# A change to a kernel

A Trainium2 kernel in Tile. Each change is traced through the code before it is run; then its result is given, and at the end why.

## The inputs

From the reference program:

~~~python
D_MODEL = 1024
BATCH = 1
SEQ = 256
DEPTH = 2
F32 = jnp.float32
GRID_W = 64
CTX_LEN = 256
EPS = 1e-6
LRU_WIDTH = D_MODEL // 2
LRU_BLOCKS = 8
LRU_BLOCK = LRU_WIDTH // LRU_BLOCKS
LRU_C = 8.0
CONV_W = 4
CONV_PAD = (2, 1)
GLA_HEADS = 4
GLA_DK = 64
GLA_DV = 128
GLA_KEY = GLA_HEADS * GLA_DK
GLA_VAL = GLA_HEADS * GLA_DV
GLA_RANK = 16
GLA_TAU = 16.0
GLA_CHUNK = 64
MIX_WIDTH = LRU_WIDTH + GLA_VAL
EVEN_SPLITS = (LRU_WIDTH, LRU_WIDTH, GLA_KEY, GLA_KEY, GLA_VAL, GLA_VAL, GLA_RANK, GLA_RANK)
EVEN_IN = sum(EVEN_SPLITS)
ATT_HEADS = 8
KV_HEADS = 2
Q_PER_KV = ATT_HEADS // KV_HEADS
HEAD_DIM = 128
ROPE_THETA = 10000.0
Q_BLOCK = 128
QKV_SPLITS = (ATT_HEADS * HEAD_DIM, KV_HEADS * HEAD_DIM, KV_HEADS * HEAD_DIM)
QKV_WIDTH = sum(QKV_SPLITS)
N_GROUPS = 4
EXPERTS_PER_GROUP = 4
N_EXPERTS = N_GROUPS * EXPERTS_PER_GROUP
EXPERT_HIDDEN = 512
TOP_K = 2
kernel_name = "hybrid_rglru_gla_gqa_hmoe_dit"
~~~

The reference program's inputs, by name, type and shape:

~~~text
x: float32 [1, 256, 1024]
c: float32 [1, 1024]
ctx: float32 [1, 256, 1024]
c_ctx: float32 [1024]
norm1: float32 [2, 1024]
norm2: float32 [2, 1024]
w_ada: float32 [2, 1024, 6144]
b_ada: float32 [2, 6144]
ev_w_in: float32 [1, 1024, 2592]
ev_conv_w: float32 [1, 4, 512]
ev_conv_b: float32 [1, 512]
ev_lru_wa: float32 [1, 2, 8, 64, 64]
ev_lru_ba: float32 [1, 2, 512]
ev_lru_wi: float32 [1, 2, 8, 64, 64]
ev_lru_bi: float32 [1, 2, 512]
ev_lru_lam: float32 [1, 2, 512]
ev_gla_wg: float32 [1, 2, 16, 256]
ev_gla_bg: float32 [1, 2, 256]
ev_gla_norm: float32 [1, 128]
ev_w_out: float32 [1, 1024, 1024]
od_w_qkv: float32 [1, 1024, 1536]
od_q_norm: float32 [1, 128]
od_k_norm: float32 [1, 128]
od_w_o: float32 [1, 1024, 1024]
moe_wg: float32 [2, 1024, 4]
moe_bg: float32 [2, 4]
moe_we: float32 [2, 1024, 16]
moe_be: float32 [2, 16]
moe_w1: float32 [2, 16, 1024, 512]
moe_w3: float32 [2, 16, 1024, 512]
moe_w2: float32 [2, 16, 512, 1024]
~~~

## The kernel

This version passes the check below. Parts that the changes do not touch are left out, as marked.

~~~python
from contextlib import ExitStack
import numpy as np
import concourse.bass as bass
import concourse.tile as tile
from concourse import mybir
from concourse._compat import with_exitstack
from concourse.masks import make_identity
F32 = mybir.dt.float32
F32R = mybir.dt.float32r
BF16 = mybir.dt.bfloat16
I32 = mybir.dt.int32
AF = mybir.ActivationFunctionType
# ... lines 13 to 16 left out
P = 128
D = 1024
KD = D // P
NTOK = 512
EPS = 1e-6
NE = 16
FAR = 16384.0
HEADS = 4
# ... lines 25 to 34 stand in the diff
    nc = tc.nc
    act, dve, pool, pe, sp = nc.scalar, nc.vector, nc.gpsimd, nc.tensor, nc.sync
    const = ctx.enter_context(tc.tile_pool(name="const", bufs=1))
    rt = ctx.enter_context(tc.tile_pool(name="rt", bufs=1))
    raw_p = ctx.enter_context(tc.tile_pool(name="raw", bufs=N_RAW))
    split_p = ctx.enter_context(tc.tile_pool(name="split", bufs=N_SPLIT))
    acc_p = ctx.enter_context(tc.tile_pool(name="acc", bufs=N_ACC, space=PSUM))
    aux_p = ctx.enter_context(tc.tile_pool(name="aux", bufs=3, space=PSUM))
    ada_p = ctx.enter_context(tc.tile_pool(name="ada", bufs=1, space=PSUM))
    dram = ctx.enter_context(tc.tile_pool(name="dram", bufs=1, space=DRAM))
# ... lines 45 to 48 left out
        return acc_p.tile([P, 512], F32, tag="acc", name="acc")
    def aux():
        return aux_p.tile([P, 512], F32, tag="aux", name="aux")
    order, where = [], {}
    slots = [(raw_p, "raw")] * N_RAW
    def plan(key, src):
        where[key] = len(order)
        order.append((key, src))
# ... lines 57 to 59 left out
    def ada_src(l, j, k):
        return I["w_ada"][l].rearrange("(p k) n -> p k n", k=KD)[:, k, j * 2048:(j + 1) * 2048]
    loaded = {}
    state = {"next": 0, "turn": 0}
    def feed(key):
        i = where[key]
        while state["next"] < min(len(order), i + len(slots)):
            k, src = order[state["next"]]
            pl, tag = slots[state["turn"] % len(slots)]
            r = pl.tile([P, 2048], F32, tag=tag, name="raw")
            sp.dma_start(r, src)
# ... lines 71 to 83 left out
    for b in range(2):
        for h in (1, 0):
            plan(("w_out", b, h), I["w_out"][b, :, h * 2048:(h + 1) * 2048])
            for _ in range(min(ADA_PER, len(ada_left))):
                plan(("ada", *ada_left[0]), ada_src(*ada_left.pop(0)))
    for a in ada_left:
        plan(("ada", *a), ada_src(*a))
    def w13(n, l, e, h):
        w = I[("w1", "w3")[n]][l, e].rearrange("(p k) n -> p (k n)", k=KD)
        plan((n, l, e, h), w[:, h * 2048:(h + 1) * 2048])
    def w2_(l, e, h):
        w = I["w2"][l, e].rearrange("(p k) n -> p (k n)", k=4)
# ... lines 96 to 104 left out
    for b in (2, 0, 1):
        plan_unit("w_qkv", I["w_qkv"], b)
    for b in range(2):
        plan_unit("w_o", I["w_o"], b)
# ... lines 109 to 115 left out
                w2_(1, e + o, h)
    ident = const.tile([P, P], F32, name="ident")
    make_identity(nc, ident)
    cv = const.tile([P, KD, 2], F32, name="cv")
    sp.dma_start(cv, I["cvec"])
    n1c = const.tile([P, 2, KD], F32, name="n1c")
# ... lines 122 to 136 stand in the diff
        v = const.tile([P, n], F32, tag="rs_v", name="rs_v", bufs=4)
        t = const.tile([P, n], F32, tag="rs_t", name="rs_t", bufs=4)
        dve.tensor_scalar(v, ssum, scale, EPS, op0=ALU.mult, op1=ALU.add)
        pool.tensor_tensor(dst, v, half_neg[:, 0:n], op=ALU.pow)
        dve.tensor_tensor(t, dst, dst, op=ALU.mult)
        dve.scalar_tensor_tensor(t, t, -0.5, v, op0=ALU.mult, op1=ALU.mult)
        dve.scalar_tensor_tensor(dst, t, 1.5, dst, op0=ALU.add, op1=ALU.mult)
    ada_ps = {}
    def ada_step(l, j, k):
        if k == 0:
            ada_ps["ps"] = ada_p.tile([P, 512], F32, tag="ada", name="ada")
# ... lines 148 to 154 stand in the diff
    ada_todo = [(l, j, k) for l in range(2) for j in range(3) for k in range(KD)]
    def ada_go(n):
        for _ in range(min(n, len(ada_todo))):
            ada_step(*ada_todo.pop(0))
    def ada_cols(l):
        ps = aux()
        for q in range(4):
            pe.transpose(ps[:, q * P:(q + 1) * P], mod[:, q * P:(q + 1) * P], ident)
        v = ps.rearrange("p (q c r) -> p q c r", q=4, c=4)
        r0 = 6 * l
        A1 = const.tile([P, KD, 2], F32, name=f"A1{l}")
        B1 = const.tile([P, KD, 2], F32, name=f"B1{l}")
        for h in range(2):
            n = n1c[:, l, 4 * h:4 * h + 4].unsqueeze(2).to_broadcast([P, 4, 2])
            dve.scalar_tensor_tensor(A1[:, 4 * h:4 * h + 4, :], v[:, :, 2 + h, r0:r0 + 2], 1.0, n,
# ... lines 170 to 185 stand in the diff
        dve.scalar_tensor_tensor(n2, mod, 1.0, n2, op0=ALU.add, op1=ALU.mult)
        return n2
    def split(src, on_act=True):
        hi = split_p.tile([P, 1024], F32R, tag="hi", name="whi")
        lo = split_p.tile([P, 1024], F32R, tag="lo", name="wlo")
        with tc.high_priority():
            if on_act:
                act.activation(hi, src, AF.Copy)
            else:
                dve.tensor_copy(hi, src)
            dve.tensor_tensor(lo, src, hi.bitcast(F32), op=ALU.subtract)
        return hi, lo
    def mm3(ps, a, b, first, last):
        pe.matmul(ps, a[0], b[0], start=first, stop=False)
        pe.matmul(ps, a[0], b[1], start=False, stop=False)
        pe.matmul(ps, a[1], b[0], start=False, stop=last)
    def unit_cols(name, b, hT, done, tokens_still, tiles=range(4), halves=(0, 1), after=None, on_act=True):
        hh, hl = hT
        pss = {m: acc() for m in tiles}
        for n, h in enumerate(halves):
            raw = feed((name, b, h))
            for q in range(2):
                wh, wl = split(raw[:, q * 1024:(q + 1) * 1024], on_act)
                for m in tiles:
                    for kk in range(2):
                        k = 4 * h + 2 * q + kk
                        first, last = n + q + kk == 0, n + q + kk == 3
                        tok = slice(m * P, (m + 1) * P)
                        if tokens_still:
                            w = [x[:, kk * 512:(kk + 1) * 512] for x in (wh, wl)]
                            mm3(pss[m], (hh[:, k, tok], hl[:, k, tok]), w, first, last)
                        else:
                            w = [x[:, kk * 512 + m * P:kk * 512 + (m + 1) * P] for x in (wh, wl)]
                            mm3(pss[m], w, (hh[:, k, :], hl[:, k, :]), first, last)
                    if n + q == 2:
                        done(m, pss[m])
# ... lines 222 to 228 stand in the diff
        hlo = hp.tile([P, KD, NTOK], F32R, tag="hlo", name="hlo")
        for t in range(4):
            jk = split_p.tile([P, D], F32R, tag="hi", name="jk")
            act.activation(jk, xres[:, t, :], AF.Square, accum_out=ss[:, t:t + 1])
            rsqrt(rs[:, t:t + 1], ss[:, t:t + 1], 1, 1.0 / D)
        xn = []
        for t in range(4):
            x = xres[:, t, :] if l == 0 else hp.tile([P, D], F32, tag="x4", name=f"xn{t}", bufs=4)
            dve.tensor_scalar(x, xres[:, t, :], rs[:, t:t + 1], None, op0=ALU.mult)
            xn.append(x)
        xts = []
        for k in range(KD):
# ... lines 241 to 247 stand in the diff
            ada_go(KD)
        A1, B1 = ada_cols(l)
        for k, xt in enumerate(xts):
            for i, sl in ((1, slice(0, 256)), (0, slice(256, 512))):
                dve.tensor_scalar(xt[:, sl], xt[:, sl], A1[:, k, i:i + 1], B1[:, k, i:i + 1],
                                  op0=ALU.mult, op1=ALU.add)
            act.activation(hhi[:, k, :], xt, AF.Copy)
            dve.tensor_tensor(hlo[:, k, :], xt, hhi[:, k, :].bitcast(F32), op=ALU.subtract)
        return hhi, hlo
# ... lines 257 to 263 left out
    def load_router():
        sp.dma_start(rwt, I["rw"])
        sp.dma_start(rbt, I["rb"])
        sp.dma_start(summer, I["summer"])
        sp.dma_start(pri, I["pri"])
        sp.dma_start(iota, I["iota"])
        sp.dma_start(tid, I["tid"])
        pool.memset(tri, 1.0)
        pool.affine_select(tri[:, 0, :], tri[:, 0, :], pattern=[[1, P]], compare_op=ALU.is_gt, fill=0.0,
                           base=0, channel_multiplier=-1)
    h2d = {l: dram.tile([(4, 2)[l] * P, D], F32, name=f"h2d{l}") for l in range(2)}
# ... lines 275 to 281 stand in the diff
            return rt.tile([P, NT, *shape], F32, tag=name, name=name)
        n2 = scale2(tmp, l)
        A2, B2 = {}, {}
        pl = aux()
# ... lines 286 to 293 stand in the diff
            x = xres[:, t0 + t, :]
            ss, rs = (rt.tile([P, 1], F32, tag=f"r2{n}{t}", name="r2") for n in range(2))
            jk = split_p.tile([P, D], F32R, tag="hi", name="jk")
            act.activation(jk, x, AF.Square, accum_out=ss)
            rsqrt(rs, ss, 1, 1.0 / D)
            h2 = h2_of(t)
            R.h2.append(h2)
            hv = h2.rearrange("q (k p) -> q p k", k=KD)
            for n in range(2):
                a = tmp("xa2")
                dve.scalar_tensor_tensor(a, x[:, n * 512:(n + 1) * 512], rs, A2[i][n], op0=ALU.mult, op1=ALU.mult)
                dve.tensor_tensor(hv[:, n * 64:(n + 1) * 64, :], a.rearrange("q (p k) -> q p k", k=KD),
                                  B2[i][n].rearrange("q (p k) -> q p k", k=KD), op=ALU.add)
            if l == 0:
                sp.dma_start(h2d[l][t * P:(t + 1) * P, :], h2)
            for hf in range(2):
                ps = aux()
                for kk in range(4):
                    k = 4 * hf + kk
                    pe.transpose(ps[:, kk * P:(kk + 1) * P], h2[:, k * P:(k + 1) * P], ident)
                hT = tmp("h2T")
                act.activation(hT, ps, AF.Copy)
                for kk in range(4):
                    pe.matmul(pl[32 * kk:32 * kk + 32, t * P:(t + 1) * P], rwt[:, l, 4 * hf + kk, :],
                              hT[:, kk * P:(kk + 1) * P], start=(hf == 0), stop=(hf == 1))
        ls = tmp("ls")
        act.activation(ls[:, 0:NTK], pl[:, 0:NTK], AF.Copy)
        pt = aux()
        for t in range(NT):
            pe.matmul(pt[:, t * 32:(t + 1) * 32], ls[:, t * P:(t + 1) * P], summer, start=True, stop=True)
        lg = st("lg", 20)
        dve.tensor_tensor(lg, pt[:, 0:NT * 32].rearrange("p (t e) -> p t e", t=NT)[:, :, 0:20],
                          rbt[:, l:l + 1, :].to_broadcast([P, NT, 20]), op=ALU.add)
        pri3 = pri.unsqueeze(1).to_broadcast([P, NT, 4])
# ... lines 328 to 346 left out
        e2 = st("e2", 4)
# ... lines 348 to 374 left out
        R.cnt = rt.tile([P, 1], I32, tag="cnti", name="cnti")
        dve.tensor_reduce(cnt, pp[:, 64:64 + NE], axis=AX.X, op=ALU.max)
        dve.tensor_copy(R.cnt, cnt)
        def prepare():
# ... lines 379 to 381 left out
            for k in range(2):
# ... lines 383 to 385 left out
                row = rt.tile([P, NT], F32, tag=f"dst{k}", name=f"dst{k}")
# ... lines 387 to 406 left out
        R.M, R.pos, R.wq, R.prepare, R.tables = M, pos, wq, prepare, tables
# ... lines 408 to 417 left out
    def spare(l, wk, d4, e, jx, jw):
# ... lines 419 to 427 left out
        for hf in range(2):
            ps = aux()
            for kk in range(4):
                k = 4 * hf + kk
                pe.transpose(ps[:, kk * P:(kk + 1) * P], xg[:, k * P:(k + 1) * P], ident)
            act.activation(xT[:, hf * 512:(hf + 1) * 512], ps, AF.Copy)
        he = wk.tile([P, 4, P], F32, tag="he", name="hev")
        for m in range(4):
            ps = aux()
            for n, w in enumerate((I["w1"], I["w3"])):
                wt = d4("wv")
                src = w[l, bass.ds(e, 1)].rearrange("o (p k) n -> (o p) k n", k=KD)
                sp.dma_start(wt.rearrange("p (k n) -> p k n", k=KD), src[:, :, m * P:(m + 1) * P])
# ... lines 441 to 443 left out
            sl = wk.tile([P, 512], F32, tag="sl", name="slv")
            act.activation(sl[:, 0:P], ps[:, 0:P], AF.Silu)
            dve.tensor_tensor(he[:, m, :], sl[:, 0:P], ps[:, P:2 * P], op=ALU.mult)
        ps = aux()
        for k in range(4):
            pe.transpose(ps[:, k * P:(k + 1) * P], he[:, k, :], ident)
        hT = wk.tile([P, 512], F32, tag="sl", name="hTv")
        act.activation(hT, ps, AF.Copy)
        y = d4("yv")
        for m in range(4):
            wt = d4("wv")
            src = I["w2"][l, bass.ds(e, 1)].rearrange("o (k p) n -> (o p) k n", p=P)
            sp.dma_start(wt.rearrange("p (k n) -> p k n", k=4), src[:, :, m * 256:(m + 1) * 256])
            ps = aux()
            for k in range(4):
                pe.matmul(ps[:, 0:256], hT[:, k * P:(k + 1) * P], wt[:, k * 256:(k + 1) * 256],
                          start=(k == 0), stop=(k == 3))
            act.activation(y[:, m * 256:(m + 1) * 256], ps[:, 0:256], AF.Copy, scale=cw)
        scatter(l, ci[:, 1:2], y)
    for t in range(4):
        src = I["ctx"] if t < 2 else I["x"]
        sp.dma_start(xres[:, t, :], src[(t % 2) * P:(t % 2 + 1) * P, :])
# ... lines 466 to 481 stand in the diff
    sp4, nsp4, e_, w_, w2s, s_ = (const.tile([P, 4, 2], F32, name=f"lam{n}") for n in range(6))
    act.activation(e_, lam, AF.Abs)
    act.activation(e_, e_, AF.Exp, scale=-1.0)
    dve.tensor_scalar(w_, e_, 2.0, None, op0=ALU.add)
    dve.reciprocal(w_, w_)
# ... lines 487 to 489 left out
    for n in (13, 11, 9, 7, 5, 3, 1):
        dve.tensor_tensor(s_, s_, w2s, op=ALU.mult)
        dve.tensor_scalar(s_, s_, 1.0 / n, None, op0=ALU.add)
    dve.tensor_tensor(s_, s_, w_, op=ALU.mult)
    dve.tensor_scalar(w_, lam, -1.0, 0.0, op0=ALU.mult, op1=ALU.max)
# ... lines 495 to 545 stand in the diff
    gnb = const.tile([P, P], F32, name="gnb")
    sp.dma_start(gnb, I["gnb"])
    msk = const.tile([P, 2, P], I32, name="msk")
# ... lines 549 to 564 stand in the diff
            k = 2 * c + kk
            hf = tmp("hf")
            dve.tensor_tensor(hf, hT[0][:, k, :].bitcast(F32), hT[1][:, k, :].bitcast(F32), op=ALU.add)
# ... lines 568 to 623 stand in the diff
                row = slice(pr * CH, (pr + 1) * CH)
# ... lines 625 to 655 stand in the diff
            at = {}
            for d in range(2):
                a = tmp("at")
                pool.memset(a, 0.0)
                ps = aux()
                for ti in range(2):
# ... lines 662 to 668 stand in the diff
                at[d] = a
            ps = aux()
            for ti in range(2):
                t = 2 * tpr + ti
# ... lines 673 to 708 stand in the diff
        dve.tensor_scalar(x2, x2, 0.044715, 1.0, op0=ALU.mult, op1=ALU.add)
# ... lines 710 to 732 stand in the diff
            sl = slice(n * 512, (n + 1) * 512)
            dve.tensor_tensor(y, ps, g1[int(t < 2)][n], op=ALU.mult)
            dve.tensor_tensor(xres[:, t, sl], xres[:, t, sl], y, op=ALU.add)
        unit_cols("w_out", n, (mhi, mlo), add_res, True, halves=(1, 0),
                  after=lambda n=n: ada_go(ADA_PER if n == 0 else 0))
    for t in range(4):
        D_(f"x1{t}", xres[:, t, :])
# ... lines 740 to 748 stand in the diff
    pa.close()
    pm = ExitStack()
    wk = pm.enter_context(tc.tile_pool(name="wk", bufs=2))
    def d4(name):
        return wk.tile([P, D], F32, tag="d4", name=name, bufs=5)
    rv = nc.values_load(R.cnt[0:1, 0:1], min_val=0, max_val=NTOK)
    with tc.If(rv > P):
        for base in range(P, NTOK, P):
            jx, jw = R.tables(base, "tv", d4)
# ... lines 758 to 760 left out
    def prep_x(e):
# ... lines 762 to 767 left out
        for hf in range(2):
            ps = aux()
            for kk in range(4):
                k = 4 * hf + kk
                pe.transpose(ps[:, kk * P:(kk + 1) * P], xg[:, k * P:(k + 1) * P], ident)
            a, b = (x[:, 4 * hf:4 * hf + 4, :].rearrange("p k n -> p (k n)") for x in (xh, xl))
            act.activation(a, ps, AF.Copy)
            dve.tensor_tensor(b, ps, a.bitcast(F32), op=ALU.subtract)
# ... lines 776 to 779 left out
        raw = feed((n, 0, e, h))
# ... lines 781 to 790 left out
    for e in range(NE):
        hidden(e, 0, 1)
        sl = wk.tile([P, 512], F32, tag="sl", name="sl")
# ... lines 794 to 799 left out
        ps = aux()
# ... lines 801 to 805 left out
        dve.tensor_tensor(hl, ps, hh.bitcast(F32), op=ALU.subtract)
        if e + 1 < NE:
            hidden(e + 1, 0, 0)
        py = [acc(), acc()]
        for h in range(2):
            raw = feed((2, 0, e, h))
            for q in range(2):
                wh, wl = split(raw[:, q * 1024:(q + 1) * 1024])
                k = 2 * h + q
                ks = slice(k * P, (k + 1) * P)
                for n in range(2):
                    ws = slice(n * 512, (n + 1) * 512)
# ... lines 818 to 821 left out
        for n in range(2):
            act.activation(y[:, n * 512:(n + 1) * 512], py[n], AF.Copy, scale=wgt[:, e:e + 1])
        scatter(0, ix[:, NE + e:NE + e + 1], y)
    def rowt(name):
        return wk.tile([P, 512], F32, tag="g2", name=name, bufs=5)
    g2 = [rows(rowt, i, 2, mod, 2) for i in range(2)]
    def add_moe(l, d4, t, NT, g2):
        ya, yb = d4("ya"), d4("yb")
        for k, y in ((0, ya), (1, yb)):
            act.dma_start(y, yd[l][(k * NT + t) * P:(k * NT + t + 1) * P, :])
        dve.tensor_tensor(ya, ya, yb, op=ALU.add)
        for n in range(2):
            sl = slice(n * 512, (n + 1) * 512)
            x = xres[:, 4 - NT + t, sl]
            dve.tensor_tensor(ya[:, sl], ya[:, sl], g2[n], op=ALU.mult)
            dve.tensor_tensor(x, x, ya[:, sl], op=ALU.add)
    for t in range(4):
        add_moe(0, d4, t, 4, g2[int(t < 2)])
    pm.close()
    for t in range(4):
        D_(f"x2{t}", xres[:, t, :])
    pb = ExitStack()
    hp1 = pb.enter_context(tc.tile_pool(name="hp1", bufs=1))
# ... lines 845 to 855 stand in the diff
        jk = hp1.tile([P, P], F32, tag="jk", name="jk", bufs=2)
        y = tmp1("hy")
        for h in range(n):
            act.activation(jk, raw[:, h * P:(h + 1) * P], AF.Square, accum_out=hs_[:, h:h + 1])
        rsqrt(rs, hs_, n, 1.0 / P)
        for h in range(n):
            sl = slice(h * P, (h + 1) * P)
            dve.scalar_tensor_tensor(y[:, sl].rearrange("p (two j) -> p j two", two=2),
                                     raw[:, sl].rearrange("p (j two) -> p j two", two=2), rs[:, h:h + 1],
# ... lines 865 to 868 left out
        z, a, b = tmp1("hz"), tmp1("ha"), tmp1("hb")
        y4, z4, a4, b4 = (x[:, 0:n * P].rearrange("p (h two j) -> p h two j", h=n, two=2) for x in (y, z, a, b))
        co, si = (rope[:, t - 2, k:k + 1, :].to_broadcast([P, n, 64]) for k in range(2))
# ... lines 872 to 876 left out
        dve.tensor_tensor(z4[:, :, 0, :], a4[:, :, 0, :], b4[:, :, 0, :], op=ALU.subtract)
        dve.tensor_tensor(z4[:, :, 1, :], a4[:, :, 1, :], b4[:, :, 1, :], op=ALU.add)
        return z
    kT = [tmp1(f"kT{g}") for g in range(2)]
    vv = {}
    def take_kv(t, ps):
        r = tmp1("kv")
        act.activation(r, ps, AF.Copy)
        vv[t] = r[:, 256:512]
        z = heads(r, 1, 2, t)
        pt = aux()
        for g in range(2):
            pe.transpose(pt[:, g * P:(g + 1) * P], z[:, g * P:(g + 1) * P], ident)
# ... lines 890 to 907 left out
    olo = hp1.tile([P, KD, 256], F32R, tag="hlo", name="olo")
    SC = float(P) ** -0.5
    for h in range(8):
        b, g = h // 4, h // 4
        pT = {}
        for t in (2, 3):
            ps = acc()
            pe.matmul(ps, qT[b, t][:, (h % 4) * P:(h % 4 + 1) * P], kT[g], start=True, stop=True)
            mx = hp1.tile([P, 1], F32, tag="mx", name="mx", bufs=4)
            sm = hp1.tile([P, 1], F32, tag="sm", name="sm", bufs=4)
            dve.tensor_reduce(mx, ps, axis=AX.X, op=ALU.max)
            dve.tensor_scalar(mx, mx, -SC, None, op0=ALU.mult)
            p = tmp1("p")
            act.activation(p, ps, AF.Exp, scale=SC, bias=mx, accum_out=sm)
            dve.reciprocal(sm, sm)
            dve.tensor_scalar(p, p, sm, None, op0=ALU.mult)
            pt = aux()
            for k in range(4):
                pe.transpose(pt[:, k * P:(k + 1) * P], p[:, k * P:(k + 1) * P], ident)
            for k in range(2):
                if t == 2:
                    pT[k] = tmp1("pT")
                dst = pT[k].rearrange("p (k n) -> p k n", k=2)[:, :, (t - 2) * P:(t - 1) * P]
                act.activation(dst, pt[:, k * 256:(k + 1) * 256].rearrange("p (k n) -> p k n", k=2), AF.Copy)
# ... lines 932 to 935 left out
        act.activation(ohi[:, h, :], po[:, 0:256], AF.Copy)
        dve.tensor_tensor(olo[:, h, :], po[:, 0:256], ohi[:, h, :].bitcast(F32), op=ALU.subtract)
    g1 = rows(tmp1, 0, 4, mod, 0)
    for n in range(2):
        def add_res1(t, ps, n=n):
            y = tmp1("y")
            x = xres[:, 2 + t, n * 512:(n + 1) * 512]
# ... lines 943 to 949 stand in the diff
    HC = P // 2
    def d4b(name):
        return wk.tile([P, D], F32, tag="d4", name=name, bufs=5)
    def rowt1(name):
        return wk.tile([P, 512], F32, tag="g2", name=name, bufs=3)
    g2 = rows(rowt1, 0, 5, mod, 2)
    rv = nc.values_load(R.cnt[0:1, 0:1], min_val=0, max_val=2 * P)
    with tc.If(rv > HC):
# ... lines 958 to 961 left out
        for t in range(2):
            pool.dma_start(h2d[1][t * P:(t + 1) * P, :], R.h2[t])
        R.prepare()
        for base in range(HC, 2 * P, P):
            jx, jw = R.tables(base, "tv", d4b)
# ... lines 967 to 974 left out
    dve.tensor_tensor(mt, R.M[0], R.M[1], op=ALU.add)
    dve.scalar_tensor_tensor(pm_, R.pos, 1.0, mt, op0=ALU.add, op1=ALU.mult)
    dve.tensor_scalar(pm_, pm_, -1.0, None, op0=ALU.add)
    OH, CT = [], {}
    for t in range(2):
        oh = wk.tile([P, NE, HC], F32, name=f"OH{t}", bufs=1)
        dve.tensor_tensor(oh, iota[:, 0:HC].unsqueeze(1).to_broadcast([P, NE, HC]),
                          pm_[:, t, :].unsqueeze(2).to_broadcast([P, NE, HC]), op=ALU.is_equal)
        OH.append(oh)
    for k in range(2):
        dst = wt if k == 0 else tw
        dve.tensor_tensor(dst, R.M[k], R.wq[k].to_broadcast([P, 2, NE]), op=ALU.mult)
# ... lines 987 to 991 left out
            ps = ada_p.tile([P, 512], F32, tag="ada", name="gat")
# ... lines 993 to 1011 left out
    for p in range(NE // 2):
# ... lines 1013 to 1021 left out
        sl = wk.tile([P, 512], F32, tag="sl", name="sl")
# ... lines 1023 to 1026 left out
        ps = ada_p.tile([P, 512], F32, tag="ada", name="heT")
        for k in range(4):
            pe.transpose(ps[:, k * P:(k + 1) * P], he[:, k, :], ident)
        hT_ = wk.tile([P, 512], F32, tag="hT", name="hT")
        act.activation(hT_, ps, AF.Copy)
        ps = ada_p.tile([P, 512], F32, tag="ada", name="cT")
        for t in range(2):
            pe.transpose(ps[:, t * P:(t + 1) * P], OW[t][:, 2 * p:2 * p + 2, :].rearrange("p e s -> p (e s)"), ident)
        ct_ = wk.tile([P, 256], F32, tag="ct", name="ct")
        act.activation(ct_, ps[:, 0:256], AF.Copy)
        py = [aux(), aux()]
# ... lines 1038 to 1051 left out
    for t in range(2):
        for n in range(2):
            sl = slice(n * 512, (n + 1) * 512)
            y = wk.tile([P, 512], F32, tag="sl", name="yo")
# ... lines 1056 to 1061 left out
def _layout(i):
# ... lines 1063 to 1068 left out
    n2 = np.zeros((2, P, 512), np.float32)
    ba = np.zeros((P, 512), np.float32)
    for c in range(4):
        for s in range(2):
            for l in range(2):
                if c < 2:
                    n2[l, 32 * c + 2 * (3 * l + 2) + s] = i["norm2"][l, c * 512:(c + 1) * 512]
                for j in range(3):
                    ba[32 * c + 2 * (3 * l + j) + s] = i["b_ada"].reshape(2, 3, 4, 512)[l, j, c]
    f["n2rows"] = n2
    f["bada"] = ba
    def units(w, cols):
        w = w.reshape(KD, P, -1).transpose(1, 0, 2)
        return np.stack([w[:, :, c:c + 512].reshape(P, KD * 512) for c in cols])
    w = i["ev_w_in"][0]
    f["w_in"] = units(w, (0, 1024, 1536, 2048, 512))
    f["w_lr"] = w.reshape(KD, P, -1).transpose(1, 0, 2)[:, :, 2560:2592]
# ... lines 1086 to 1091 left out
    f["rope"] = np.stack([np.cos(ang), np.sin(ang)], 1).astype(np.float32).reshape(2, P, 2, 64).transpose(1, 0, 2, 3)
    qk = np.concatenate([i["od_q_norm"], i["od_k_norm"]])
    f["qkn"] = np.broadcast_to(qk[None], (P, 2, P))
    pc = np.zeros((P, 4, 12), np.float32)
    rows = [*i["ev_conv_w"][0], i["ev_conv_b"][0], *i["ev_lru_ba"][0], *i["ev_lru_bi"][0], *i["ev_lru_lam"][0]]
    for n, r in enumerate(rows):
        pc[:, :, n] = r.reshape(4, P).T
    f["pcol"] = pc
    f["gbc"] = i["ev_gla_bg"][0].reshape(2, 2, P).transpose(2, 0, 1)
    wg = np.zeros((P, 2, 256), np.float32)
    for c in range(4):
        for d in range(2):
            wg[32 * c + 16 * d:32 * c + 16 * d + 16, d] = i["ev_gla_wg"][0, d]
    f["wg4"] = wg.reshape(P, 512)
    f["gnb"] = np.broadcast_to(i["ev_gla_norm"][0], (P, P))
    bd = np.zeros((2, 2, P, 4, P), np.float32)
    for g, nm in enumerate(("ev_lru_wa", "ev_lru_wi")):
# ... lines 1109 to 1115 stand in the diff
    rw = np.zeros((2, P, KD, 32), np.float32)
    rw[..., 0:4] = i["moe_wg"].reshape(2, P, KD, 4)
    rw[..., 4:20] = i["moe_we"].reshape(2, P, KD, NE)
    f["rw"] = rw.transpose(1, 0, 2, 3)
    rb = np.concatenate([i["moe_bg"], i["moe_be"]], axis=1)
    f["rb"] = np.broadcast_to(rb[None], (P, 2, 20))
# ... lines 1122 to 1140 left out
~~~

## The check

Each version is built for the chip and then run in the instruction-level simulator with its race detector on. The run must end, and the outputs must be finite and agree with the reference within bounds. A version can fail by a data race, a semaphore race, a deadlock, NaN or inf, wrong values, a read of memory that it has not written, or a refusal by the build. The simulator fills memory that was never written with NaN and refuses most reads of bytes that still belong to an earlier tile. Tile gives a tile its slot at its first write; tiles of one tag take their slots in the order in which the code first writes them, while other ready work may be reordered; a deadlock over slots is found when the kernel is built.

## Change 1, to the kernel above

~~~diff
--- before.py
+++ after.py
@@ -25,10 +25,11 @@
 CH = 64
 GELU_C = 0.7978845608028654
 ADA_PER = 3
-N_TMP0 = 27
+N_TMP0 = 7
+N_WIDE = 8
 N_TMP1 = 22
 N_ACC = 4
-N_RAW = 5
+N_RAW = 4
 N_SPLIT = 4
 @with_exitstack
 def backbone(ctx, tc, I, out, dbg=None):
@@ -122,15 +123,13 @@
     sp.dma_start(n1c, I["n1c"])
     mod = const.tile([P, 512], F32, name="mod")
     sp.dma_start(mod, I["bada"])
-    cT = const.tile([P, 6, KD, 32], F32, name="cT")
+    cT = const.tile([P, KD, 42], F32, name="cT")
     pool.memset(cT, 0.0)
     ce = const.tile([P, KD, 2], F32, name="ce")
     act.activation(ce, cv, AF.Exp, scale=-1.0)
     dve.tensor_scalar(ce, ce, 1.0, None, op0=ALU.add)
     dve.reciprocal(ce, ce)
-    dve.tensor_tensor(ce, cv, ce, op=ALU.mult)
-    for b in range(6):
-        pool.tensor_copy(cT[:, b, :, 2 * b:2 * b + 2], ce)
+    dve.tensor_tensor(cT[:, :, 10:12], cv, ce, op=ALU.mult)
     half_neg = const.tile([P, 16], F32, name="half_neg")
     pool.memset(half_neg, -0.5)
     def rsqrt(dst, ssum, n, scale):
@@ -148,7 +147,7 @@
         ps, b = ada_ps["ps"], 3 * l + j
         r = feed(("ada", l, j, k))
         for c in range(4):
-            pe.matmul(ps[32 * c:32 * c + 32, :], cT[:, b, k, :], r[:, c * 512:(c + 1) * 512],
+            pe.matmul(ps[32 * c:32 * c + 32, :], cT[:, k, 10 - 2 * b:42 - 2 * b], r[:, c * 512:(c + 1) * 512],
                       start=(k == 0), stop=(k == KD - 1))
         if k == KD - 1:
             dve.tensor_tensor(mod, ps, mod, op=ALU.add)
@@ -170,16 +169,24 @@
                                      op0=ALU.add, op1=ALU.mult)
             dve.tensor_copy(B1[:, 4 * h:4 * h + 4, :], v[:, :, h, r0:r0 + 2])
         return A1, B1
-    def rows(alloc, i, b, m, c):
+    def rows(alloc, i, b, m, c, row_alloc=None):
         t = alloc("modc")
         pool.dma_start(t.rearrange("(c r) n -> c r n", r=32)[c:c + 2, 0, :],
                        m.rearrange("(c r) n -> c r n", r=32)[c:c + 2, 2 * b + i, :])
         out_ = []
         for h in range(2):
-            r = alloc("row")
+            r = (row_alloc or alloc)("row")
             pool.partition_broadcast(r, t[32 * (c + h):32 * (c + h) + 1, :])
             out_.append(r)
         return out_
+    def carve(wide):
+        left = []
+        def take(name):
+            if not left:
+                w = wide(name)
+                left.extend(w[:, m, :] for m in range(4))
+            return left.pop(0)
+        return take
     def scale2(alloc, l):
         n2 = alloc("n2")
         sp.dma_start(n2, I["n2rows"][l])
@@ -222,7 +229,7 @@
             if after:
                 after()
     xres = const.tile([P, 4, D], F32, name="xres")
-    def norm_T(l, hp, tmp):
+    def norm_T(l, hp, wide):
         ss = const.tile([P, 4], F32, name=f"ss1{l}")
         rs = const.tile([P, 4], F32, name=f"rs1{l}")
         hhi = hp.tile([P, KD, NTOK], F32R, tag="hhi", name="hhi")
@@ -241,7 +248,9 @@
             ps = aux()
             for t in range(4):
                 pe.transpose(ps[:, t * P:(t + 1) * P], xn[t][:, k * P:(k + 1) * P], ident)
-            xt = tmp("xt")
+            if k % 4 == 0:
+                xw = wide("xw")
+            xt = xw[:, k % 4, :]
             act.activation(xt, ps, AF.Copy)
             xts.append(xt)
         if l == 0:
@@ -275,7 +284,7 @@
     yd = {l: dram.tile([2 * (4, 2)[l] * P, D], F32, name=f"yd{l}") for l in range(2)}
     class Route:
         pass
-    def route(l, NT, hp, tmp, stream, h2_of):
+    def route(l, NT, wide, tmp, stream, h2_of):
         R = Route()
         t0, NTK = 4 - NT, NT * P
         def st(name, *shape):
@@ -286,8 +295,9 @@
         for t in range(NT):
             i = stream(t)
             if i not in A2:
-                A2[i] = rows(tmp, i, 3 * l + 2, n2, 0)
-                B2[i] = rows(tmp, i, 3 * l + 1, mod, 2)
+                cut = carve(wide)
+                A2[i] = rows(tmp, i, 3 * l + 2, n2, 0, cut)
+                B2[i] = rows(tmp, i, 3 * l + 1, mod, 2, cut)
         R.h2 = []
         for t in range(NT):
             i = stream(t)
@@ -466,16 +476,16 @@
     pa = ExitStack()
     hp = pa.enter_context(tc.tile_pool(name="hp", bufs=1))
     tp = pa.enter_context(tc.tile_pool(name="tp", bufs=N_TMP0))
+    wp = pa.enter_context(tc.tile_pool(name="wp", bufs=N_WIDE))
     def tmp(name="t"):
         return tp.tile([P, 512], F32, tag="t", name=name)
-    hT = norm_T(0, hp, tmp)
+    def wide(name="w"):
+        return wp.tile([P, 2072], F32, tag="w", name=name)[:, 0:2048].rearrange("p (m n) -> p m n", m=4)
+    hT = norm_T(0, hp, wide)
     pcol = const.tile([P, 4, 12], F32, name="pcol")
     sp.dma_start(pcol, I["pcol"])
-    bd = {}
-    for d in range(2):
-        for g in range(2):
-            bd[g, d] = tmp(f"bd{g}{d}")
-            sp.dma_start(bd[g, d], I["bd"][g, d])
+    bd = wide("bd")
+    sp.dma_start(bd, I["bd"])
     hb = const.tile([P, 4, 4], F32, name="hb")
     dve.tensor_scalar(hb, pcol[:, :, 5:9], 0.5, None, op0=ALU.mult)
     lam = pcol[:, :, 9:11]
@@ -495,51 +505,47 @@
     dve.scalar_tensor_tensor(s_, s_, 2.0, w_, op0=ALU.mult, op1=ALU.add)
     dve.tensor_scalar(sp4, s_, 4.0, None, op0=ALU.mult)
     dve.tensor_scalar(nsp4, s_, -4.0, None, op0=ALU.mult)
-    u, hsum = {}, {}
-    xa = hp.tile([P, 4, 518], F32, tag="xa", name="xa")
+    xa = wp.tile([P, 4, 518], F32, tag="w", name="xa")
     for o in (0, 1, 258, 259, 260, 517):
         pool.memset(xa[:, :, o:o + 1], 0.0)
+    u = wide("u")
     def take_xa(m, ps):
         v = xa[:, m, :].rearrange("p (s n) -> p s n", s=2)
         act.activation(v[:, :, 2:258], ps.rearrange("p (s n) -> p s n", s=2), AF.Copy)
-        um = tmp(f"u{m}")
-        u3 = um.rearrange("p (s n) -> p s n", s=2)
+        u3 = u[:, m, :].rearrange("p (s n) -> p s n", s=2)
         dve.tensor_scalar(u3, v[:, :, 0:256], pcol[:, m, 0:1], pcol[:, m, 4:5], op0=ALU.mult, op1=ALU.add)
         for j in range(1, 4):
             dve.scalar_tensor_tensor(u3, v[:, :, j:j + 256], pcol[:, m, j:j + 1], u3,
                                      op0=ALU.mult, op1=ALU.add)
-        u[m] = um
+    hsum = {}
     def lru(d):
-        A, B, Q = {}, {}, {}
+        th, a, b, q = (wide(n) for n in ("th", "a", "b", "q"))
         for m in range(4):
             blk = slice(m * P, (m + 1) * P)
             pr, pi = aux(), aux()
-            pe.matmul(pr, bd[0, d][:, blk], u[m], start=True, stop=True)
-            pe.matmul(pi, bd[1, d][:, blk], u[m], start=True, stop=True)
-            th, a, b, q = tmp("th"), tmp("a"), tmp("b"), tmp("q")
-            act.activation(th, pr, AF.Tanh, scale=0.5, bias=hb[:, m, d:d + 1])
-            act.activation(b, pi, AF.Tanh, scale=0.5, bias=hb[:, m, 2 + d:3 + d])
-            act.activation(a, th, AF.Exp, scale=nsp4[:, m, d:d + 1], bias=nsp4[:, m, d:d + 1])
-            act.activation(th, th, AF.Tanh, scale=sp4[:, m, d:d + 1], bias=sp4[:, m, d:d + 1])
-            dve.scalar_tensor_tensor(b, b, 1.0, u[m], op0=ALU.add, op1=ALU.mult)
-            pool.tensor_tensor(q, a, a, op=ALU.mult)
-            dve.scalar_tensor_tensor(q, q, 1.0, th, op0=ALU.add, op1=ALU.mult)
-            A[m], B[m], Q[m] = a, b, q
+            pe.matmul(pr, bd[:, 2 * d, blk], u[:, m, :], start=True, stop=True)
+            pe.matmul(pi, bd[:, 2 * d + 1, blk], u[:, m, :], start=True, stop=True)
+            act.activation(th[:, m, :], pr, AF.Tanh, scale=0.5, bias=hb[:, m, d:d + 1])
+            act.activation(b[:, m, :], pi, AF.Tanh, scale=0.5, bias=hb[:, m, 2 + d:3 + d])
+            act.activation(a[:, m, :], th[:, m, :], AF.Exp, scale=nsp4[:, m, d:d + 1], bias=nsp4[:, m, d:d + 1])
+            act.activation(th[:, m, :], th[:, m, :], AF.Tanh, scale=sp4[:, m, d:d + 1], bias=sp4[:, m, d:d + 1])
+            dve.scalar_tensor_tensor(b[:, m, :], b[:, m, :], 1.0, u[:, m, :], op0=ALU.add, op1=ALU.mult)
+            pool.tensor_tensor(q[:, m, :], a[:, m, :], a[:, m, :], op=ALU.mult)
+            dve.scalar_tensor_tensor(q[:, m, :], q[:, m, :], 1.0, th[:, m, :], op0=ALU.add, op1=ALU.mult)
+        act.activation(q, q, AF.Sqrt, scale=0.25)
         for m in range(4):
-            act.activation(Q[m], Q[m], AF.Sqrt, scale=0.25)
-        for m in range(4):
-            a, b = A[m], B[m]
-            pool.tensor_tensor(b, b, Q[m], op=ALU.mult)
-            h = tmp("h")
+            h, am, bm = th[:, m, :], a[:, m, :], b[:, m, :]
+            (pool if m % 2 else dve).tensor_tensor(bm, bm, q[:, m, :], op=ALU.mult)
             if d == 0:
-                dve.tensor_tensor_scan(h, a, b, 0.0, op0=ALU.mult, op1=ALU.add)
-                hsum[m] = h
+                dve.tensor_tensor_scan(h, am, bm, 0.0, op0=ALU.mult, op1=ALU.add)
             else:
                 for s, init in ((0, 0.0), (256, h[:, 0:1])):
                     sl = slice(s, s + 256)
-                    dve.tensor_tensor_scan(h[:, sl][:, ::-1], a[:, sl][:, ::-1], b[:, sl][:, ::-1],
+                    dve.tensor_tensor_scan(h[:, sl][:, ::-1], am[:, sl][:, ::-1], bm[:, sl][:, ::-1],
                                            init, op0=ALU.mult, op1=ALU.add)
-                pool.tensor_tensor(hsum[m], hsum[m], h, op=ALU.add)
+                pool.tensor_tensor(hsum[0][:, m, :], hsum[0][:, m, :], h, op=ALU.add)
+        if d == 0:
+            hsum[0] = th
     unit_cols("w_in", 0, hT, take_xa, False)
     gbc = const.tile([P, 2, 2], F32, name="gbc")
     sp.dma_start(gbc, I["gbc"])
@@ -549,16 +555,14 @@
     sp.dma_start(msk, I["gmask"])
     wlr = hp.tile([P, KD, 32], F32, name="wlr")
     sp.dma_start(wlr, I["w_lr"])
-    lru(0)
-    qk = {}
-    def take_qk(m, ps):
-        qk[m] = tmp(f"qk{m}")
-        with tc.high_priority():
-            act.activation(qk[m], ps, AF.Copy)
-    unit_cols("w_in", 1, hT, take_qk, False, after=lambda: ada_go(ADA_PER))
-    lru(1)
     wg4 = tmp("wg4")
     sp.dma_start(wg4, I["wg4"])
+    lru(0)
+    qk = wide("qk")
+    def take_qk(m, ps):
+        with tc.high_priority():
+            act.activation(qk[:, m, :], ps, AF.Copy)
+    unit_cols("w_in", 1, hT, take_qk, False, after=lambda: ada_go(ADA_PER))
     plr = aux()
     for kk in range(2):
         for c in range(4):
@@ -568,56 +572,58 @@
             pe.matmul(plr[32 * c:32 * c + 32, :], wlr[:, k, :], hf, start=(kk == 0), stop=(kk == 1))
     lrp = tmp("lrp")
     act.activation(lrp, plr, AF.Copy)
-    v_ = {}
+    az, mz = wide("az"), wide("mz")
+    for n in range(4):
+        d, ct = n // 2, n % 2
+        pz = aux()
+        pe.matmul(pz, wg4[:, n * P:(n + 1) * P], lrp, start=True, stop=True)
+        bias = gbc[:, d, ct:ct + 1]
+        act.activation(az[:, n, :], pz, AF.Abs, bias=bias)
+        dve.tensor_scalar(mz[:, n, :], pz, bias, 0.0, op0=ALU.add, op1=ALU.min)
+    act.activation(az, az, AF.Exp, scale=-1.0)
+    act.activation(az, az, AF.Ln, bias=1.0)
+    smk = []
+    for d in range(2):
+        smk.append(tmp("smk"))
+        pool.memset(smk[d], 1.0)
+        pool.memset(smk[d].rearrange("p (c i) -> p c i", i=CH)[:, :, (0, CH - 1)[d]:(1, CH)[d]], 0.0)
+    for n in range(4):
+        r = slice(None) if n < 2 else slice(None, None, -1)
+        dve.tensor_tensor(mz[:, n, :], mz[:, n, :], az[:, n, :], op=ALU.subtract)
+        dve.tensor_tensor_scan(az[:, n, r], smk[n // 2][:, r], mz[:, n, r], 0.0, op0=ALU.mult, op1=ALU.add)
+    g = az
+    qg, kg, kd = wide("qg"), wide("kg"), mz
+    dec = const.tile([P, 4, 8], F32, name="dec")
+    for d in range(2):
+        dd = slice(2 * d, 2 * d + 2)
+        g4 = g[:, dd, :].rearrange("p n (c i) -> p (n c) i", i=CH)
+        last = g4[:, :, CH - 1:CH] if d == 0 else g4[:, :, 0:1]
+        dve.tensor_tensor(kd[:, dd, :].rearrange("p n (c i) -> p (n c) i", i=CH), g4,
+                          last.to_broadcast([P, 16, CH]), op=ALU.subtract)
+        act.activation(kd[:, dd, :], kd[:, dd, :], AF.Exp, scale=-1.0 / 16)
+        act.activation(dec[:, dd, :], last.rearrange("p (n c) o -> p n (c o)", n=2), AF.Exp, scale=1.0 / 16)
+        dve.tensor_tensor(kd[:, dd, :], kd[:, dd, :], qk[:, 2:4, :], op=ALU.mult)
+        act.activation(kg[:, dd, :], g[:, dd, :], AF.Exp, scale=-1.0 / 16)
+        pool.tensor_tensor(kg[:, dd, :], kg[:, dd, :], qk[:, 2:4, :], op=ALU.mult)
+        act.activation(qg[:, dd, :], g[:, dd, :], AF.Exp, scale=1.0 / 16)
+        dve.scalar_tensor_tensor(qg[:, dd, :], qg[:, dd, :], 0.125, qk[:, 0:2, :], op0=ALU.mult, op1=ALU.mult)
+    vt = wide("v")
     def take_v(m, ps):
-        v_[m] = tmp(f"v{m}")
         with tc.high_priority():
-            act.activation(v_[m], ps, AF.Copy)
+            act.activation(vt[:, m, :], ps, AF.Copy)
     unit_cols("w_in", 2, hT, take_v, True, after=lambda: ada_go(ADA_PER))
-    g_, qg, kg, kdT, dec = {}, {}, {}, {}, {}
-    for d in range(2):
-        smk = tmp("smk")
-        pool.memset(smk, 1.0)
-        pool.memset(smk.rearrange("p (c i) -> p c i", i=CH)[:, :, (0, CH - 1)[d]:(1, CH)[d]], 0.0)
-        for ct in range(2):
-            pz = aux()
-            pe.matmul(pz, wg4[:, d * 256 + ct * P:d * 256 + (ct + 1) * P], lrp, start=True, stop=True)
-            az, mz = tmp("az"), tmp("mz")
-            bias = gbc[:, d, ct:ct + 1]
-            act.activation(az, pz, AF.Abs, bias=bias)
-            dve.tensor_scalar(mz, pz, bias, 0.0, op0=ALU.add, op1=ALU.min)
-            act.activation(az, az, AF.Exp, scale=-1.0)
-            act.activation(az, az, AF.Ln, bias=1.0)
-            pool.tensor_tensor(mz, mz, az, op=ALU.subtract)
-            r = slice(None) if d == 0 else slice(None, None, -1)
-            dve.tensor_tensor_scan(az[:, r], smk[:, r], mz[:, r], 0.0, op0=ALU.mult, op1=ALU.add)
-            g_[d, ct] = az
-    for d in range(2):
-        for ct in range(2):
-            g = g_[d, ct]
-            g3 = g.rearrange("p (c i) -> p c i", i=CH)
-            last = g3[:, :, CH - 1:CH] if d == 0 else g3[:, :, 0:1]
-            e1, e2, e3 = tmp("qg"), tmp("kg"), tmp("kd")
-            dve.tensor_tensor(e3.rearrange("p (c i) -> p c i", i=CH), g3,
-                              last.to_broadcast([P, 8, CH]), op=ALU.subtract)
-            act.activation(e3, e3, AF.Exp, scale=-1.0 / 16)
-            pool.tensor_tensor(e3, e3, qk[2 + ct], op=ALU.mult)
-            dc = const.tile([P, 8], F32, name=f"dec{d}{ct}")
-            act.activation(dc, last.rearrange("p c o -> p (c o)"), AF.Exp, scale=1.0 / 16)
-            act.activation(e1, g, AF.Exp, scale=1.0 / 16)
-            dve.scalar_tensor_tensor(e1, e1, 0.125, qk[ct], op0=ALU.mult, op1=ALU.mult)
-            act.activation(e2, g, AF.Exp, scale=-1.0 / 16)
-            dve.tensor_tensor(e2, e2, qk[2 + ct], op=ALU.mult)
-            ps = aux()
-            for t in range(4):
-                pe.transpose(ps[:, t * P:(t + 1) * P], e3[:, t * P:(t + 1) * P], ident)
-            kt = tmp("kdT")
-            act.activation(kt, ps, AF.Copy)
-            qg[d, ct], kg[d, ct], kdT[d, ct], dec[d, ct] = e1, e2, kt, dc
+    kdT = wide("kdT")
+    for n in range(4):
+        ps = aux()
+        for t in range(4):
+            pe.transpose(ps[:, t * P:(t + 1) * P], kd[:, n, t * P:(t + 1) * P], ident)
+        act.activation(kdT[:, n, :], ps, AF.Copy)
+    lru(1)
     S = {}
     for d in range(2):
         seq = list(range(8)) if d == 0 else [3, 2, 1, 0, 7, 6, 5, 4]
         for ct in range(2):
+            n4 = 2 * d + ct
             dsb = [aux(), aux()]
             for c in seq[:-1]:
                 pr, t = c % 2, c // 2
@@ -625,31 +631,30 @@
                 for hp_ in range(2):
                     h = 2 * ct + hp_
                     pe.matmul(dsb[pr][hp_ * CH:(hp_ + 1) * CH, t * P:(t + 1) * P],
-                              kdT[d, ct][row, t * P + hp_ * CH:t * P + (hp_ + 1) * CH],
-                              v_[t][row, h * P:(h + 1) * P], start=True, stop=True)
-            st = xres[:, 2 * d + ct, :].rearrange("p (c e) -> p c e", c=8)
+                              kdT[row, n4, t * P + hp_ * CH:t * P + (hp_ + 1) * CH],
+                              vt[row, t, h * P:(h + 1) * P], start=True, stop=True)
+            st = xres[:, n4, :].rearrange("p (c e) -> p c e", c=8)
             for n, c in enumerate(seq[:-1]):
                 nx = seq[n + 1]
                 ds = dsb[c % 2][:, (c // 2) * P:(c // 2 + 1) * P]
                 if n == 0:
                     dve.tensor_copy(st[:, nx, :], ds)
                 else:
-                    dve.scalar_tensor_tensor(st[:, nx, :], st[:, c, :], dec[d, ct][:, c:c + 1], ds,
+                    dve.scalar_tensor_tensor(st[:, nx, :], st[:, c, :], dec[:, n4, c:c + 1], ds,
                                              op0=ALU.mult, op1=ALU.add)
             S[d, ct] = st
-    sg = {}
+    sg = wide("sg")
     def take_r(m, ps):
-        th = tmp("rth")
+        th = sg[:, m, :]
         act.activation(th, ps, AF.Tanh, scale=0.5)
         dve.scalar_tensor_tensor(th, th, 1.0, ps, op0=ALU.add, op1=ALU.mult)
         th3 = th.rearrange("p (h e) -> p h e", h=4)
         dve.scalar_tensor_tensor(th3, th3, 0.5, gnb.unsqueeze(1).to_broadcast([P, 4, P]),
                                  op0=ALU.mult, op1=ALU.mult)
-        sg[m] = th
     unit_cols("w_in", 3, hT, take_r, True, after=lambda: ada_go(ADA_PER))
     oss = const.tile([P, 16], F32, name="oss")
     ors = const.tile([P, 16], F32, name="ors")
-    osb = {}
+    ob = wide("ob")
     for tpr in range(2):
         for pr in range(2):
             row = slice(pr * CH, (pr + 1) * CH)
@@ -662,7 +667,7 @@
                     tok = slice((2 * tpr + ti) * P, (2 * tpr + ti + 1) * P)
                     for ct in range(2):
                         pe.matmul(ps[:, (2 * ti + ct) * P:(2 * ti + ct + 1) * P],
-                                  kg[d, ct][row, tok], qg[d, ct][row, tok], start=True, stop=True)
+                                  kg[row, 2 * d + ct, tok], qg[row, 2 * d + ct, tok], start=True, stop=True)
                 dve.copy_predicated(a.rearrange("p (n i) -> p n i", n=4),
                                     msk[:, d:d + 1, :].to_broadcast([P, 4, P]),
                                     ps.rearrange("p (n i) -> p n i", n=4))
@@ -673,36 +678,35 @@
                 for ct in range(2):
                     h = 2 * ct + pr
                     reg = slice((2 * ti + ct) * P, (2 * ti + ct + 1) * P)
-                    ops = [(ps[:, reg], at[d][:, reg], v_[t][:, h * P:(h + 1) * P], False) for d in range(2)]
+                    ops = [(ps[:, reg], at[d][:, reg], vt[:, t, h * P:(h + 1) * P], False) for d in range(2)]
                     for cp in range(2):
                         c = 2 * t + cp
                         dirs = [d for d in range(2) if c != (0, 3)[d]]
                         for d in dirs:
-                            ops.append((ps[cp * CH:(cp + 1) * CH, reg], qg[d, ct][row, c * CH:(c + 1) * CH],
+                            ops.append((ps[cp * CH:(cp + 1) * CH, reg], qg[row, 2 * d + ct, c * CH:(c + 1) * CH],
                                         S[d, ct][row, c, :], d == dirs[-1]))
                     for n, (o, l, r, last) in enumerate(ops):
                         pe.matmul(o, l, r, start=(n == 0), stop=last)
-            o, jk = tmp("o"), tmp("jk")
+            o, jk = ob[:, 2 * tpr + pr, :], tmp("jk")
             act.activation(o, ps, AF.Copy)
             for ti in range(2):
                 for ct in range(2):
                     reg = slice((2 * ti + ct) * P, (2 * ti + ct + 1) * P)
                     n = (2 * tpr + ti) * 4 + 2 * ct + pr
                     act.activation(jk[:, 0:P], o[:, reg], AF.Square, accum_out=oss[:, n:n + 1])
-            osb[tpr, pr] = o
     rsqrt(ors, oss, 16, 1.0 / P)
     mhi = hp.tile([P, KD, NTOK], F32R, tag="hhi", name="mhi")
     mlo = hp.tile([P, KD, NTOK], F32R, tag="hlo", name="mlo")
-    yb = {}
+    yb = sg
     for t in range(4):
-        yb[t] = tmp(f"yb{t}")
         for h in range(4):
             n = 4 * t + h
             ct, pr = h // 2, h % 2
             reg = slice((2 * (t % 2) + ct) * P, (2 * (t % 2) + ct + 1) * P)
-            dve.scalar_tensor_tensor(yb[t][:, h * P:(h + 1) * P], osb[t // 2, pr][:, reg], ors[:, n:n + 1],
-                                     sg[t][:, h * P:(h + 1) * P], op0=ALU.mult, op1=ALU.mult)
-    ya = {}
+            hs_ = slice(h * P, (h + 1) * P)
+            dve.scalar_tensor_tensor(yb[:, t, hs_], ob[:, 2 * (t // 2) + pr, reg], ors[:, n:n + 1],
+                                     sg[:, t, hs_], op0=ALU.mult, op1=ALU.mult)
+    ya = hsum[0]
     def take_ga(m, ps):
         x2, x3 = tmp("ga2"), tmp("ga3")
         act.activation(x2, ps, AF.Square)
@@ -710,23 +714,23 @@
         dve.tensor_tensor(x3, x2, ps, op=ALU.mult)
         act.activation(x3, x3, AF.Tanh, scale=GELU_C)
         dve.scalar_tensor_tensor(x3, x3, 1.0, ps, op0=ALU.add, op1=ALU.mult)
-        dve.scalar_tensor_tensor(x3, x3, 0.5, hsum[m], op0=ALU.mult, op1=ALU.mult)
-        ya[m] = x3
+        dve.scalar_tensor_tensor(ya[:, m, :], x3, 0.5, ya[:, m, :], op0=ALU.mult, op1=ALU.mult)
     unit_cols("w_in", 4, hT, take_ga, False, after=lambda: ada_go(ADA_PER))
     for b in range(4):
         ps = aux()
         for t in range(4):
-            pe.transpose(ps[:, t * P:(t + 1) * P], yb[t][:, b * P:(b + 1) * P], ident)
+            pe.transpose(ps[:, t * P:(t + 1) * P], yb[:, t, b * P:(b + 1) * P], ident)
         act.activation(mhi[:, 4 + b, :], ps, AF.Copy)
         dve.tensor_tensor(mlo[:, 4 + b, :], ps, mhi[:, 4 + b, :].bitcast(F32), op=ALU.subtract)
     for m in range(4):
-        act.activation(mhi[:, m, :], ya[m], AF.Copy)
-        dve.tensor_tensor(mlo[:, m, :], ya[m], mhi[:, m, :].bitcast(F32), op=ALU.subtract)
+        act.activation(mhi[:, m, :], ya[:, m, :], AF.Copy)
+        dve.tensor_tensor(mlo[:, m, :], ya[:, m, :], mhi[:, m, :].bitcast(F32), op=ALU.subtract)
     load_router()
     for t in range(4):
         src = I["ctx"] if t < 2 else I["x"]
         pool.dma_start(xres[:, t, :], src[(t % 2) * P:(t % 2 + 1) * P, :])
-    g1 = [rows(tmp, i, 1, mod, 0) for i in range(2)]
+    cut = carve(wide)
+    g1 = [rows(tmp, i, 1, mod, 0, cut) for i in range(2)]
     for n in range(2):
         def add_res(t, ps, n=n):
             y = tmp("y")
@@ -740,9 +744,9 @@
     h2x = {}
     def h2_of(t):
         if t % 2 == 0:
-            h2x[t // 2] = hp.tile([P, 2, D], F32, tag="xa", name="h2x")
+            h2x[t // 2] = wide("h2x").rearrange("p m n -> p (m n)").rearrange("p (t d) -> p t d", t=2)
         return h2x[t // 2][:, t % 2, :]
-    R = route(0, 4, hp, tmp, lambda t: int(t < 2), h2_of)
+    R = route(0, 4, wide, tmp, lambda t: int(t < 2), h2_of)
     R.prepare()
     ix, wgt = R.tables(0, "t0", tmp)
     ada_go(100)
@@ -845,11 +849,13 @@
     tp1 = pb.enter_context(tc.tile_pool(name="tp1", bufs=N_TMP1))
     def tmp1(name="t"):
         return tp1.tile([P, 512], F32, tag="t", name=name)
+    def wide1(name):
+        return hp1.tile([P, 4, 512], F32, tag="xw", name=name, bufs=2)
     rope = hp1.tile([P, 2, 2, 64], F32, name="rope")
     pool.dma_start(rope, I["rope"])
     qkn = hp1.tile([P, 2, P], F32, name="qkn")
     pool.dma_start(qkn, I["qkn"])
-    hT = norm_T(1, hp1, tmp1)
+    hT = norm_T(1, hp1, wide1)
     def heads(raw, w, n, t):
         hs_ = hp1.tile([P, n], F32, tag="hs", name="hs", bufs=4)
         rs = hp1.tile([P, n], F32, tag="hr", name="hr", bufs=4)
@@ -943,7 +949,7 @@
             dve.tensor_tensor(y, ps, g1[n], op=ALU.mult)
             dve.tensor_tensor(x, x, y, op=ALU.add)
         unit_cols("w_o", n, (ohi, olo), add_res1, True, (0, 1))
-    R = route(1, 2, hp1, tmp1, lambda t: 0, lambda t: xres[:, t, :])
+    R = route(1, 2, wide1, tmp1, lambda t: 0, lambda t: xres[:, t, :])
     pb.close()
     pm = ExitStack()
     wk = pm.enter_context(tc.tile_pool(name="wk1", bufs=2))
@@ -1109,7 +1115,7 @@
         for n in range(8):
             r = 64 * (n % 2)
             bd[g, :, r:r + 64, n // 2, r:r + 64] = i[nm][0, :, n]
-    f["bd"] = bd.reshape(2, 2, P, 512)
+    f["bd"] = bd.reshape(2, 2, P, 512).transpose(2, 1, 0, 3).reshape(P, 4, 512)
     j, q = np.arange(P)[:, None], np.arange(P)[None, :]
     same = j // CH == q // CH
     f["gmask"] = np.stack([same & (j <= q), same & (j >= q)], axis=1).astype(np.int32)
~~~

### Trace

1. Hunks in order.
 - Constants: `N_TMP0` 27 to 7, new `N_WIDE = 8`, `N_RAW` 5 to 4.
 - `cT` becomes `[P, KD, 42]` with one copy of the vector at columns 10:12, and `ada_step` slices a window of it.
 - `rows` gets `row_alloc`, and `carve` is new.
 - `norm_T` and `route` take `wide`.
 - Pool `wp`, tag "w", is new: `[P, 2072]`, 8 slots. `bd`, `xa`, `u` and the lru tiles `th, a, b, q` move to it, as do `qk`, `az`, `mz`, `qg`, `kg`, `vt`, `kdT`, `sg`, `ob` and `h2x`.
 - `lru(1)` moves from after `unit_cols("w_in", 1, ...)` to after the `kdT` transposes.
 - `ya` and `yb` reuse `hsum[0]` and `sg`.
 - `wide1` adds tag "xw" with 2 slots; `_layout` reorders `bd`.

2. `cT` window. For b=0 the slice is 10:42, so the data sits at output rows 0,1. For b=3 it is 4:36, rows 6,7. For b=5 it is 0:32, rows 10,11. Rows 2b, 2b+1 are what the old layout gave, and width 42 covers all windows. The write `cT[:, :, 10:12]` on dve follows the pool memset of the same tile, and the overlap orders them. Values agree.

3. `bd` layout. `transpose(2, 1, 0, 3)` of [g, d, P, 512] gives [P, d, g, 512], so the flat index is 2d+g. The reads are `bd[:, 2 * d, blk]` for g=0 and `2 * d + 1` for g=1. They match.

4. Shapes. `wide` cuts 0:2048 of 2072 into 4×512; `xa` is 4×518 = 2072 elements, the same slot size. In the decay block `g4` is [P, 16, 64] and `last` is [P, 16, 1], rearranged to [P, 2, 8] against `dec[:, dd, :]` of [P, 2, 8]. For n=2,3 the reversed `r` applies to mask, input and output alike, as before. In the state update `dec[:, n4, c:c + 1]` has n4 = 2d+ct, matching `az` index n. Indexing closes.

5. Norm slots. `xw` takes a tile at k=0 and k=4, two in all, both held until `hhi`/`hlo` are built. In phase 1 tag "xw" has `bufs=2` for that, and route's `cut` there uses `rows` twice, four rows, one wide tile. Closed.

6. Space in the first phase, per partition. Pool tp falls by 20×2048 = 40960; xa's tag falls by 8288; raw falls by 8192; `cT` goes from 6144 to 1344, down 4800. `wp` adds 8×8288 = 66304. Net growth is 4064 bytes. Several rt tiles stand in left-out lines, so the total cannot be formed. This stays a modest risk of refusal.

7. Question: do 8 slots of tag "w" suffice through the first half? First writes in code order are xw, xw, bd, xa, u, then th0, a0, b0, q0. At q0, the ninth, both xw tiles have had their last readers in `norm_T`, so it gets a slot. After `lru(0)`, xa, a0, b0 and q0 have no more readers. `th` survives through `hsum[0] = th`. Then comes qk. Live: bd, u, th0, qk, which is 4.

8. Gate block: az, mz make 6; qg, kg make 8 (bd, u, th0, qk, az, mz, qg, kg). This fits exactly. After the last `qg` multiply, az and qk have no reader left. `vt` makes bd, u, th0, kd(mz), qg, kg, vt = 7, and `kdT` makes 8. After its transposes kd is free, leaving 7: bd, u, th0, qg, kg, vt, kdT.

9. Now `lru(1)`: `th, a, b, q = (wide(n) for n in ("th", "a", "b", "q"))`. The tile() calls take nothing, the first writes do. At m=0, `act.activation(th[:, m, :], pr, ...)` takes the eighth slot. `act.activation(b[:, m, :], pi, ...)` needs a ninth. Who can free one?
 - bd and u are read by `pe.matmul(pr, bd[:, 2 * d, blk], u[:, m, :], ...)` for m up to 3, and u again by the b product, which needs b.
 - th0 is read at `pool.tensor_tensor(hsum[0][:, m, :], ...)` in this call and again in `take_ga`.
 - qg, kg and vt are read in the attention loop, after `lru(1)`.
 - kdT is read by the state matmuls into `dsb`.

10. Can the state matmuls run ahead and free kdT? They write `dsb = [aux(), aux()]`, and tag "aux" has 3 bufs with first writes in code order. Before `dsb` come pr, pi for m=0..3. pr0 is freed by the th write, while pi0 waits for b. pr1 goes the same way and pi1 is held; pr2 is freed and pi2 is held. The three aux slots are then pi0, pi1, pi2, and pr3 cannot be written, so `dsb` cannot be either. kdT stays live.

11. Does that result depend on the aux count? Suppose kdT were freed. b takes its slot, then `a` at m=0 needs another and q one more. The remaining holders qg, kg, vt are released only after all of the attention loop. That loop drains its PSUM through `o = ob[:, 2 * tpr + pr, :]`, and `ob` has tag "w" with its first write after those of a, q and sg. So a waits for vt, qg or kg, and their last readers wait for ob, which waits for a. The cycle holds there too. `lru(1)` needs 7 + 4 = 11 tiles from 8 slots.

12. Could scheduling lift `lru(1)` to its old place, where bd, u, th0, qk plus four make exactly 8? First writes of one tag keep code order, so th1 cannot precede az, mz, qg, kg, vt or kdT. No schedule escapes.

13. Remaining places. `yb = sg` is written in place from `sg[:, t, hs_]`, an elementwise overwrite. `ya` likewise overwrites `hsum[0]` at the element read. `carve` in `g1` takes one wide tile for four rows. Tag "t" holds wg4, lrp, hf and two smk, then two `at` tiles and jk, within 7 as printed. The `feed` lookahead follows `len(slots)` with `N_RAW` 4, though its other lines are left out. None of these comes before the cycle.

14. Weighing: the 11-against-8 demand on tag "w" in the moved `lru(1)` is certain on every schedule and would be found at build time as a slot deadlock. The space growth of 4064 bytes is only possible and would be a refusal. The forecast is a deadlock over the "w" slots at the first write of `b` in `lru(1)`.

Verdict before the run: it deadlocks (chance of passing: 4 in 100).

### Result

The version deadlocked.

~~~text
DeadlockException: Deadlock detected!
Tile b_1001 (needed by I-1008, InstActivation from kernel.py::529) is waiting for a slot of tag 'w' of pool 'wp' (bufs=8); all of that tag's slots are held by bd_318, kdT_974, kg_793, qg_792, th_512, th_999, u_361, v_811.
Tile aux_1036 (needed by I-1038, InstMatmult from kernel.py::526) is waiting for a slot of tag 'aux' (without tag= or offset=, a tile's tag is its name) of pool 'aux' (bufs=3); all of that tag's slots are held by aux_1004, aux_1015, aux_1026.
Tile acc_1535 (needed by I-1545, InstMatmult from kernel.py::206) is waiting for a slot of tag 'acc' (without tag= or offset=, a tile's tag is its name) of pool 'acc' (bufs=4); all of that tag's slots are held by acc_1157, acc_1158, acc_1159, acc_1160.
Tile whi_1787 (needed by I-1789, InstActivation from kernel.py::200) is waiting for a slot of tag 'hi' of pool 'split' (bufs=4); all of that tag's slots are held by whi_1541, whi_1569, whi_1617, whi_1645.
Tile raw_2012 (needed by I-2013, InstDMACopy from kernel.py::71) is waiting for a slot of tag 'raw' (without tag= or offset=, a tile's tag is its name) of pool 'raw' (bufs=4); all of that tag's slots are held by raw_1705, raw_1844, raw_1932, raw_1954.
Tile ada_2422 (needed by I-2423, InstMatmult from kernel.py::150) is waiting for a slot of tag 'ada' (without tag= or offset=, a tile's tag is its name) of pool 'ada' (bufs=1); all of that tag's slots are held by ada_1843.
If the tiles on a line above must be live at the same time, raise bufs= for their tag or give some of them another tag.
  line 1143, in kernel: with tile.TileContext(nc) as tc:
~~~

## Trying a fix

Steps 9 to 12 found this: the message's th_999 is the eighth holder of tag 'w' and b_1001 the ninth request. The moved call lru(1) is the fault. Returning it before the gate tiles cuts its peak from 11 to 8, without three more slots of 8288 bytes.

~~~diff
--- before.py
+++ after.py
@@ -564,4 +564,5 @@
             act.activation(qk[:, m, :], ps, AF.Copy)
     unit_cols("w_in", 1, hT, take_qk, False, after=lambda: ada_go(ADA_PER))
+    lru(1)
     plr = aux()
     for kk in range(2):
@@ -619,5 +620,4 @@
             pe.transpose(ps[:, t * P:(t + 1) * P], kd[:, n, t * P:(t + 1) * P], ident)
         act.activation(kdT[:, n, :], ps, AF.Copy)
-    lru(1)
     S = {}
     for d in range(2):
~~~

In lru(1) the live tiles are bd, u, th0, qk and its own four, exactly 8. Afterwards th0, qk, az, mz, qg, kg, vt and kdT also make 8, and sg and ob follow released tiles. No space is added by the patch. Left-out uses of tag 't' with 7 slots, and the 16384 bytes of 'xw' in the second phase, remain modest risks that the deadlock may have hidden. Chance of passing: 85 in 100.

The patched version passed the check.

The run confirms that the patched version builds without a slot deadlock and passes; it was not run on a chip. Space and tag 't' are cleared for the build only. The patch cures the fault for the check. It gives up the late place of `lru(1)` and keeps the wide tiles. The peak of 11 named before the run is the count in code order, with nothing released inside the call. The build stops at the ninth tile, and once `b` had a slot, `bd` and `u` could be released ahead of the first writes of `a` and `q`. `N_WIDE = 11` would cover the full count at the late place, at 24864 bytes more per partition; no run tested that or a smaller increase.

## Why change 1 failed

The deciding rule, stated by the check, is that a slot is taken at first write and tiles of one tag are first written in code order. A late block must therefore find slots beside every tile whose last reader cannot run before the block's first writes. Before the change, the lru and gate tiles drew on a tag of 27 slots, and `lru(1)` ran before the gate tiles existed.

On a chip. The build stops while the instructions are being ordered, so no program exists and nothing reaches a chip.

The trace in hindsight. The forecast was right, and by the real cause: steps 8 to 10 decided it and hold.

Step 7 is false in one detail, "then th0, a0, b0, q0": the loop first writes `th`, `b`, `a`, `q`. The count of nine stands, and step 9 uses the right order.

Step 11 is false where it says that the cycle holds even with `kdT` freed. It leaves out `bd` and `u`. With `b` in a slot, each `pr` and `pi` can be drained into `th` and `b` without `a`. The last matmuls then release `bd`, and the last `b` product releases `u`, so `a` and `q` can take those slots. The deadlock does depend on the three "aux" slots, as step 10 argues: `pi0`, `pi1` and `pi2` hold them, and `pr3` cannot be written. For the same reason step 14 overstates when it calls a demand of 11 certain on every schedule; what is certain is that the ninth tile finds no slot.

Step 6's sums recount to 4064 bytes of growth. Its doubt about space is settled by the patched version, which has the same pools and builds. Step 13's claim that tag "t" stays "within 7 as printed" rested partly on left-out lines; the patched version settles it for the build. Its closing "None of these comes before the cycle" is false as written: `wg4`, `lrp`, `hf` and the two `smk` tiles are written ahead of the moved `lru(1)`, and `feed` runs before it too. They cause no fault there.

To carry over. When many small tiles are merged into a few wide ones and a block is moved, list the tiles of that tag still to be read at the block's new place and add its own first writes in code order. Where the sum exceeds the slots, check whether the last reader of at least one holder can run before the waiting write, PSUM slots included. If none can, the build deadlocks.
